# A change to a kernel

A Trainium2 kernel in raw Bass. Each change is traced through the code before it is run; then its result is given, and at the end why.

## The inputs

From the reference program:

~~~python
D_MODEL = 1024
BATCH = 1
SEQ = 2048
DEPTH = 2
RET_HEADS = 4
RET_QK_DIM = 64
RET_V_DIM = 128
RET_CHUNK = 128
MLA_HEADS = 4
MLA_Q_RANK = 384
MLA_KV_RANK = 256
MLA_NOPE_DIM = 128
MLA_ROPE_DIM = 64
MLA_V_DIM = 128
ATTN_BLOCK = 128
ROPE_DIM = 64
ROPE_BASE = 10000.0
CONV_WIDTH = D_MODEL
CONV_KERNEL = 31
EPS = 1e-6
RET_WIDTH = RET_HEADS * RET_V_DIM
MLA_WIDTH = MLA_HEADS * MLA_V_DIM
MIX_WIDTH = RET_WIDTH + MLA_WIDTH
EV_SPLITS = (RET_HEADS * RET_QK_DIM, RET_HEADS * RET_QK_DIM, RET_WIDTH, RET_WIDTH,
             MLA_Q_RANK, MLA_KV_RANK, MLA_ROPE_DIM, MLA_WIDTH)
EV_IN_WIDTH = 2 * RET_HEADS * RET_QK_DIM + 2 * RET_WIDTH + MLA_Q_RANK + MLA_KV_RANK + MLA_ROPE_DIM + MLA_WIDTH
OD_IN_WIDTH = 3 * CONV_WIDTH
N_EVEN = (DEPTH + 1) // 2
N_ODD = DEPTH // 2
kernel_name = 'hybrid_retention_mla_conformer_encoder'
~~~

The reference program's inputs, by name, type and shape:

~~~text
x: float32 [1, 2048, 1024]
c: float32 [1, 1024]
positions: int32 [1, 2048]
ada_w: float32 [2, 1024, 3072]
ada_b: float32 [2, 3072]
pre_g: float32 [2, 1024]
post_g: float32 [2, 1024]
ev_w_in: float32 [1, 1024, 2752]
ev_dec_f: float32 [1, 4]
ev_dec_b: float32 [1, 4]
ev_q_norm_g: float32 [1, 384]
ev_w_uq: float32 [1, 384, 768]
ev_kv_norm_g: float32 [1, 256]
ev_w_ukv: float32 [1, 256, 1024]
ev_w_out: float32 [1, 1024, 1024]
od_w_in: float32 [1, 1024, 3072]
od_b_in: float32 [1, 3072]
od_dw_w: float32 [1, 31, 1024]
od_dw_b: float32 [1, 1024]
od_ln_g: float32 [1, 1024]
od_ln_b: float32 [1, 1024]
od_w_out: float32 [1, 1024, 1024]
~~~

## The kernel

This version passes the check below. Parts that the changes do not touch are left out, as marked.

~~~python
import math
from contextlib import ExitStack
import concourse.bass as bass
from concourse import mybir
F32 = mybir.dt.float32
F32R = mybir.dt.float32r
I32 = mybir.dt.int32
ALU = mybir.AluOpType
ACT = mybir.ActivationFunctionType
AX = mybir.AxisListType
P = 128
D = 1024
S = 2048
NT = S // P
KD = D // P
EPS = 1e-6
H = 4
DK, DV = 64, 128
QR, KVR = 384, 256
NOPE, ROPE = 128, 64
HALF = ROPE // 2
TAPS = 31
PAD = TAPS // 2
RET_COLS = 2 * H * DK + 2 * H * DV
MLA_COLS = QR + KVR + ROPE + H * DV
SCALE = float(NOPE + ROPE) ** -0.5
BANK = 512
# ... lines 28 to 35 left out
R_END = R_DEC + 2 * H
RP_QF, RP_Q, RP_K, RP_V, RP_G, RP_ST = 0, 512, 768, 1024, 1536, 2048
# ... lines 38 to 43 stand in the diff
        self.spans = [list(x) for x in spans]
# ... lines 45 to 51 stand in the diff
        raise ValueError(f"no room for {name}: {self.spans}")
def hold(eng, st, sem, value):
    eng.wait_ge(sem, value)
    if not isinstance(value, int):
        eng.sem_inc(st.held, 1)
# ... lines 57 to 61 left out
    def sem(name):
        taken.append(nc.alloc_semaphore(name=name))
        return taken[-1]
    ctx.callback(end)
    return sem
def open_store(nc, ctx, early):
    st = Store()
    def sb(name, shape, dt=F32):
        return ctx.enter_context(nc.sbuf_tensor(name, shape, dt))
    def sb_early(name, shape, dt=F32):
        return early.enter_context(nc.sbuf_tensor(name, shape, dt))
    st.const = sb("const", [P, C_FWD])
    st.cols = sb("cols", [P, K_END])
    st.silu_c = sb("silu_c", [P, KD])
    st.gain = sb("gain", [P, 2, KD])
    st.shift = sb("shift", [P, 2, KD])
    st.gate = [sb("gate0", [P, D])]
    st.q_w = sb("q_w", [P, H, 2])
    st.k_w = sb("k_w", [P, H, 2])
    st.c_w = sb("c_w", [P, 2, H])
    st.held = ctx.enter_context(nc.semaphore("held"))
    st.neg_half = sb("neg_half", [P, 8])
    st.tail = sb("tail", [P, 8])
    st.cos = sb_early("cos", [P, NT, HALF])
    st.sin = sb_early("sin", [P, NT, HALF])
    st.table = sb_early("table", [P, C_END - C_FWD])
    st.decay = sb_early("decay", [P, H, P])
# ... lines 89 to 91 left out
    st.h_t = dram("h_t", [NT, P, D])
    st.ret_pack = dram("ret_pack", [NT, P, RP_END])
    st.mix = dram("mix", [S, D])
    st.q_t = dram("q_t", [H, P, S])
    st.k_t = dram("k_t", [H, P, S])
    st.qr_t = dram("qr_t", [H, ROPE, S])
    st.v = dram("v", [S, H * DV])
    st.mla_gate = dram("mla_gate", [S, H * DV])
    st.x1 = dram("x1", [S, D])
    st.conv = dram("conv", [KD, P, S])
    st.odd_gate = dram("odd_gate", [KD, P, S])
    return st
def setup(nc, st, const, cols, row, positions, turning, ada_w, layer, w, w_hi, w_raw, w_in, xt, x_pieces, xn, ps_h, spare):
    with ExitStack() as ctx:
        def sb(name, shape, dt=F32):
            return ctx.enter_context(nc.sbuf_tensor(name, shape, dt))
        sem = counters(nc, ctx)
# ... lines 109 to 113 left out
        low = sb("low", [P, 2 * H])
# ... lines 115 to 123 left out
        acc = spare[:, 0:2 * D]
        scale1 = sb("scale1", [P, KD])
        sq = acc[:, 0:D]
# ... lines 127 to 172 left out
        def _(act):
# ... lines 174 to 191 left out
            for k in range(KD // 2):
                at = slice(2 * k, 2 * k + 2), slice(0, BANK)
# ... lines 194 to 310 left out
def project_retention(nc, st, x, xt, xn, ps_h, w_hi, w_lo, w_raw, w_in, h_hi, h_lo, pack, ahead, ada_w):
    with ExitStack() as ctx:
        def sb(name, shape, dt=F32):
            return ctx.enter_context(nc.sbuf_tensor(name, shape, dt))
        sem = counters(nc, ctx)
# ... lines 316 to 326 left out
        def bank(name):
            return ctx.enter_context(nc.psum_tensor(name, [P, BANK], F32))
# ... lines 329 to 334 left out
        x_in = [sem(f"x_in{i}") for i in range(2)]
# ... lines 336 to 619 left out
def project_mla(nc, st, w_in, w_uq, w_ukv, first_raw, h_hi, h_lo, pack, in_raw, kr_keep, early, k_in, q_in):
    with ExitStack() as ctx:
        def sb(name, shape, dt=F32):
            return ctx.enter_context(nc.sbuf_tensor(name, shape, dt))
        sem = counters(nc, ctx)
# ... lines 625 to 627 left out
        CKV, MG = QR, QR + KVR + ROPE
        LORA = QR + KVR
# ... lines 630 to 648 left out
        ct_hi, ct_lo, kn, qn, turned = in_raw
# ... lines 650 to 654 left out
        def bank(name):
            return ctx.enter_context(nc.psum_tensor(name, [P, BANK], F32))
# ... lines 657 to 674 left out
        s_done = sem("s_done")
# ... lines 676 to 861 left out
        def _(dve):
# ... lines 863 to 943 left out
            for k in range(KD // 2):
                at = slice(2 * k, 2 * k + 2), slice(LORA, MG)
                dve.wait_ge(tail_hi, k + 1)
                dve.tensor_tensor(wi_lo[:, *at], wi_raw[:, *at], wi_hi[:, *at].bitcast(F32), ALU.subtract).then_inc(kr_lo, 1)
            for k in range(KD // 4, KD // 2):
                at = slice(2 * k, 2 * k + 2), slice(MG, MLA_COLS)
# ... lines 950 to 953 left out
        def _(pe):
# ... lines 955 to 991 left out
            def tile(t, s, pair):
                pe.wait_ge(lo_ready, t + 1)
                pe.wait_ge(kn_out, t)
                first = isinstance(t, int) and t == 0
# ... lines 996 to 1035 left out
                def up(dst, w_hi, w_lo, width, lo, n, nk, c0, done):
                    project(dst[:, 0:H * n].rearrange("p (h c) -> p h c", h=H),
                            lambda k: ct_hi[:, (c0 + k) * P:(c0 + k + 1) * P], lambda k: ct_lo[:, (c0 + k) * P:(c0 + k + 1) * P],
                            lambda k: part(w_hi, k, width, lo, n), lambda k: part(w_lo, k, width, lo, n), nk, done)
                up(ps_cq, ukv_hi, ukv_lo, NOPE + DV, 0, NOPE, KVR // P, QR // P, kn_done)
                up(ps_ckv, ukv_hi, ukv_lo, NOPE + DV, NOPE, DV, KVR // P, QR // P, v_done)
                pe.wait_ge(mg_out, t + 1)
                up(ps_mg, uq_hi, uq_lo, NOPE + ROPE, 0, NOPE, QR // P, 0, qn_done)
# ... lines 1044 to 1050 stand in the diff
        sem = counters(nc, ctx)
        QB = 4
        GQ = QB * P
        NG = H * S // GQ
        NK = S // P
        k_hi = [sb(f"k_hi{i}", [P, S], F32R) for i in range(2)]
        k_lo = [sb(f"k_lo{i}", [P, S], F32R) for i in range(2)]
        sb("before_early", [P, (early_at - nc.sbuf_base) // 4])
        assert nc.sbuf_base == early_at
        sb("early_place", [P, 5 * BANK])
        q_st, qr_st, *k_st = early
        k_st.append(sb("k_st3", [P, BANK]))
# ... lines 1063 to 1068 stand in the diff
        q_rot = [sb(f"q_rot{i}", [P, GQ], F32R) for i in range(2)]
        probs = [[sb(f"probs{i}{b}", [P, S]) for b in range(QB)] for i in range(2)]
# ... lines 1071 to 1074 left out
        gate = sb("gate_in", [P, QB, DV])
# ... lines 1076 to 1082 left out
        def bank(name):
            return ctx.enter_context(nc.psum_tensor(name, [P, BANK], F32))
# ... lines 1085 to 1090 left out
        klo_done = sem("klo_done")
# ... lines 1092 to 1094 left out
        q_ready = sem("q_ready")
        rot_hi = sem("rot_hi")
        rot_ready = sem("rot_ready")
        kr_hi = sem("kr_hi")
        kr_ready = sem("kr_ready")
        s_done = sem("scores_done")
# ... lines 1101 to 1104 left out
        pt_done = sem("pt_done")
# ... lines 1106 to 1109 left out
        inv_done = sem("inv_done")
        o_out = sem("o_out")
# ... lines 1112 to 1121 stand in the diff
        v_view = st.v.rearrange("(q b p) (h d) -> h q p b d", p=P, b=QB, d=DV)
        q_view = st.q_t.rearrange("h p (g t) -> h g p t", t=GQ)
        qr_view = st.qr_t.rearrange("h r (g t) -> h g r t", t=GQ)
        gate_view = st.mla_gate.rearrange("(g b p) (h d) -> h g p b d", p=P, b=QB, d=DV)
        mix_view = st.mix.rearrange("(g b p) (h d) -> h g p b d", p=P, b=QB, d=DV)
        ada_view = ada_w.rearrange("(k p) (a n) -> k a p n", p=P, a=2)
        def kr_rows(tensor, half, q, a):
            at = tensor[half * ROPE:(half + 1) * ROPE, q * BANK:(q + 1) * BANK]
# ... lines 1130 to 1149 left out
        def left_over(n, b, values, write):
            if b < 2:
                return (n - 2, NK - 6 + 4 * b) if write else None
# ... lines 1153 to 1160 stand in the diff
        def _(sp):
            def load_k(m4, q):
                sp.dma_start(k_st[q][:], k_view[m4 // QB][q]).then_inc(k_in[q], 16)
            def load_v(m4, q):
                sp.dma_start(v_st[q][:], v_view[m4 // QB][q]).then_inc(v_in[q], 16)
            def load_q(m):
                sp.dma_start(q_st[:], q_view[m // QB][m % QB]).then_inc(q_in, 16)
                sp.dma_start(qr_st[0:ROPE, :], qr_view[m // QB][m % QB]).then_inc(q_in, 16)
                sp.dma_start(qr_st[ROPE:P, :], qr_view[m // QB][m % QB]).then_inc(q_in, 16)
# ... lines 1170 to 1179 stand in the diff
                            sp.wait_ge(qlo_first, 1)
                        hold(sp, st, q_ready, n + 1)
                        hold(sp, st, rot_ready, n + 1)
# ... lines 1183 to 1194 left out
                    if b == 1 and write:
                        if not isinstance(n, int) or n > 2:
                            hold(sp, st, out_stored, 16 * (n - 2))
                        sp.dma_start(gate[:], gate_view[(n - 2) // QB][(n - 2) % QB]).then_inc(gate_in, 16)
# ... lines 1199 to 1210 stand in the diff
                act.wait_ge(k_in[q], 16 * (m + 1))
                act.activation(k_hi[sl][:, q * BANK:(q + 1) * BANK], k_st[q][:], ACT.Copy).then_inc(khi_done, 1)
            def exps(n, s, b, kb):
                if kb == 0:
                    act.wait_ge(bias_ready, 4 * n + b + 1)
                    if not isinstance(n, int) or n >= 2:
                        act.wait_ge(pt_done, 16 * (n - 1))
# ... lines 1218 to 1220 left out
            def turn_hi(m, kt):
                act.wait_ge(pt_done, 16 * m + kt + 1)
# ... lines 1223 to 1228 stand in the diff
                    for i in range(4):
                        if b > 0 and score:
                            exps(n, s, b - 1, i)
                        if b == 0 and values:
# ... lines 1233 to 1260 stand in the diff
                for a in range(2):
                    src = kr_keep[a * ROPE:(a + 1) * ROPE, 2 * q * P:2 * (q + 1) * P]
                    act.activation(kr_rows(kr_same, 0, q, a), src.rearrange("p (n t) -> p n t", t=P), ACT.Copy).then_inc(kr_hi, 1)
                    act.activation(kr_rows(kr_swap, 1, q, a), src.rearrange("p (n t) -> p n t", t=P), ACT.Copy).then_inc(kr_hi, 1)
# ... lines 1265 to 1267 left out
        def _(pool):
            def split_k(m, sl, q):
                hold(pool, st, khi_done, 4 * m + q + 1)
                c = slice(q * BANK, (q + 1) * BANK)
                pool.tensor_tensor(k_lo[sl][:, c], k_st[q][:], k_hi[sl][:, c].bitcast(F32), ALU.subtract).then_inc(klo_done, 1)
            def split_v(m, q):
                hold(pool, st, vhi_done, 4 * m + q + 1)
                c = slice(q * QB, (q + 1) * QB)
                pool.tensor_tensor(v_lo[:, c, :], v_st[q][:], v_hi[:, c, :].bitcast(F32), ALU.subtract).then_inc(vlo_done, 1)
            def split_q(m, sl):
                hold(pool, st, qhi_done, m + 1)
                pool.tensor_tensor(q_lo[sl][:], q_st[:], q_hi[sl][:].bitcast(F32), ALU.subtract).then_inc(q_ready, 1)
            def group(n, s, score, values, write):
                for b in range(QB):
# ... lines 1282 to 1286 left out
                    if b >= 2 and score:
                        split_v(n, b - 2)
# ... lines 1289 to 1297 stand in the diff
            over_groups(pool, group)
        @block.vector
        def _(dve):
# ... lines 1301 to 1305 left out
            def split_q(m, sl):
# ... lines 1307 to 1312 left out
                dve.tensor_tensor(q_rot[sl][ROPE:P, :], qr_st[ROPE:P, :], q_rot[sl][ROPE:P, :].bitcast(F32),
                                  ALU.subtract).then_inc(rot_ready, 1)
# ... lines 1315 to 1322 left out
            def turn_lo(m, kt):
                hold(dve, st, pthi_done, 16 * m + kt + 1)
                dve.tensor_tensor(pt_lo[kt % 4][:], ps_pt[kt % 2][:], pt_hi[kt % 4][:].bitcast(F32),
                                  ALU.subtract).then_inc(ptlo_done, 1)
            def group(n, s, score, values, write):
                for b in range(QB):
                    turned = turned_in(n, b, values, write)
                    late = left_over(n, b, values, write)
                    if b == 3 and score:
                        hold(dve, st, ada_in, 16 * (n + 1))
                        half = slice(s * 3 * D // 2, (s + 1) * 3 * D // 2)
                        if isinstance(n, int) and n < 2:
                            dve.tensor_scalar(acc[:, half], ada[:], st.silu_c[:, 0:1], None, ALU.mult).then_inc(acc_done, 1)
                        else:
                            hold(dve, st, acc_done, n - 1)
                            dve.scalar_tensor_tensor(acc[:, half], ada[:], st.silu_c[:, bass.ds(n // 2, 1)],
                                                     acc[:, half], ALU.mult, ALU.add).then_inc(acc_done, 1)
# ... lines 1340 to 1347 stand in the diff
                            turn_lo(turned[0], turned[1] + i - 2)
                        if b == 1 and i == 0 and values:
# ... lines 1350 to 1354 left out
                        split_v(n - 1, b + 2)
                    if b >= 2 and score:
# ... lines 1357 to 1365 stand in the diff
                        hold(dve, st, inv_done, n - 1)
                        for qb in range(QB):
                            ins = dve.scalar_tensor_tensor(gate[:, qb, :], ps_o[s][:, qb * P:(qb + 1) * P], inv[s][:, qb:qb + 1],
                                                           gate[:, qb, :], ALU.mult, ALU.mult)
# ... lines 1370 to 1372 left out
            dve.tensor_tensor(q_lo[0][:], q_st[:], q_hi[0][:].bitcast(F32), ALU.subtract).then_inc(qlo_first, 1)
            for q in range(QB):
                for a, (tensor, rows) in enumerate(((kr_same, 0), (kr_swap, 1))):
                    src = kr_keep[a * ROPE:(a + 1) * ROPE, 2 * q * P:2 * (q + 1) * P].rearrange("p (n t) -> p n t", t=P)
                    dve.wait_ge(kr_hi, 4 * q + 2 * a + 2)
                    high = kr_rows(tensor, rows, q, a).bitcast(F32)
                    dve.tensor_tensor(kr_rows(kr_same, 1, q, a), src, high, ALU.subtract).then_inc(kr_ready, 1)
                    dve.tensor_tensor(kr_rows(kr_swap, 0, q, a), src, high, ALU.subtract).then_inc(kr_ready, 1)
            over_groups(dve, group)
        @block.tensor
        def _(pe):
            def scores(n, s, b, kb):
                if b == 0:
                    pe.wait_ge(klo_done, 4 * n + kb + 1)
# ... lines 1387 to 1401 left out
            def turn(m, sl, kt):
# ... lines 1403 to 1408 left out
                mm.then_inc(pt_done, 1)
# ... lines 1410 to 1418 left out
            def group(n, s, score, values, write):
                for b in range(QB):
                    turned = turned_in(n, b, values, write)
                    def turn_next(i):
                        if turned:
                            turn(turned[0], s if b == 0 else 1 - s, turned[1] + i)
                    def values_next(d):
                        if turned and turned[1] + d >= 0:
                            values_of(turned[0], s if b == 0 else 1 - s, turned[1] + d)
                        elif b == 1 and write and d < 0:
                            values_of(n - 2, s, NK + d)
                    if score:
# ... lines 1431 to 1444 stand in the diff
                            mm = pe.transpose(ps_o[s][:, qb * P:(qb + 1) * P], o_t[:, qb * P:(qb + 1) * P], ident)
# ... lines 1446 to 1467 stand in the diff
        ps_x = ps_b[:, D:2 * D]
        wp_raw, wp_hi, wp_lo = wp
        row_in = sem("row_in")
        bias_in = sem("bias_in")
        bias_done = sem("bias_done")
        mod_turned = sem("mod_turned_e")
        mod_step = sem("mod_step")
        gate_done = sem("gate_done_e")
# ... lines 1476 to 1483 stand in the diff
        y_done = sem("y_done")
        ssy_done = sem("ssy_done")
# ... lines 1486 to 1497 left out
        ones = st.const[:, C_ONE:C_ONE + P]
        mix_tiles = st.mix.rearrange("(n p) d -> n p d", p=P)
# ... lines 1500 to 1505 stand in the diff
            with eng.Fori(1, NT // 2 - 2) as j:
                tile(2 * j + 1, 1, j, False, 3)
# ... lines 1508 to 1511 left out
        def _(sp):
            def load_mix(t, s):
                if not (isinstance(t, int) and t < 2):
                    hold(sp, st, m_turned, t - 1)
                sp.dma_start(mix[s][:], mix_tiles[t]).then_inc(mix_in[s], 16)
            def load_x(t, s):
                if isinstance(t, int) and t == 1:
                    sp.wait_ge(gate_done, 2)
                if not (isinstance(t, int) and t < 2):
                    hold(sp, st, x1_done, t - 1)
                sp.dma_start(xt[s][:], x_tiles[t]).then_inc(x_in[s], 16)
            def tile(t, s, pair, first, ahead):
                if ahead >= 2:
                    load_mix(t + 2, s)
                if ahead >= 1:
                    load_x(t + 1, 1 - s)
                if isinstance(t, int) and t == NT - 3:
                    sp.dma_start(wp_raw[:], wp_src).then_inc(wp_in, 16)
# ... lines 1530 to 1542 stand in the diff
        @block.scalar
        def _(act):
            def split_mix(t, s):
                act.wait_ge(m_turned, t + 1)
                if not (isinstance(t, int) and t < 2):
                    act.wait_ge(y_done, t - 1)
                act.activation(m_hi[s][:], ps_m[:], ACT.Copy).then_inc(mhi_done, 1)
            def next_norm(t, s):
                act.wait_ge(x1_done, t + 1)
                act.activation(sq, x1[s], ACT.Square, accum_out=ssx).then_inc(ssx_done, 1)
                act.wait_ge(rx_done, t + 1)
                act.wait_ge(x_turned, t)
                act.activation(xn[:], x1[s], ACT.Copy, scale=rx).then_inc(xn_done, 1)
# ... lines 1556 to 1581 left out
        def _(pool):
# ... lines 1583 to 1587 left out
            def tile(t, s, pair, first, ahead):
# ... lines 1589 to 1597 left out
                pool.tensor_tensor(x1[s], x1[s], xt[s][:], ALU.add).then_inc(x1_done, 1)
            over_tiles(pool, tile)
        @block.vector
        def _(dve):
            def split_mix(t, s):
# ... lines 1603 to 1616 stand in the diff
                    hold(dve, st, ssx_done, t - 1)
                    hold(dve, st, xn_done, t - 1)
                dve.scalar_tensor_tensor(x1[s], ps_y[s][:], ry, st.gate[0][:], ALU.mult, ALU.mult).then_inc(yn_done, 1)
            def reduce_mods(a):
# ... lines 1621 to 1631 stand in the diff
            dve.tensor_tensor(st.shift[:, 1, :], mods[:, 0:KD], st.cols[:, b0:b0 + KD], ALU.add)
            dve.tensor_tensor(scale1[:], mods[:, KD:2 * KD], st.cols[:, b0 + KD:b0 + 2 * KD], ALU.add).then_inc(mod_step, 1)
# ... lines 1634 to 1642 stand in the diff
        def _(pe):
            def turn_mix(t, s, pair):
                pe.wait_ge(mix_in[s], 16 * pair + 16)
                pe.wait_ge(mlo_done, t)
                for k in range(KD):
                    mm = pe.transpose(ps_m[:, k * P:(k + 1) * P], mix[s][:, k * P:(k + 1) * P], ident)
                mm.then_inc(m_turned, 1)
            def turn_next(t):
                pe.wait_ge(xn_done, t + 1)
                if isinstance(t, int) and t == 0:
                    pe.wait_ge(gate_ready, 2)
                pe.wait_ge(h_done, t)
                for k in range(KD):
                    mm = pe.transpose(ps_x[:, k * P:(k + 1) * P], xn[:, k * P:(k + 1) * P], ident)
                mm.then_inc(x_turned, 1)
            def tile(t, s, pair, first, ahead):
# ... lines 1659 to 1666 stand in the diff
                    c = slice(n * BANK, (n + 1) * BANK)
                    for k in range(KD):
                        hi, lo = m_hi[s][:, k * P:(k + 1) * P], m_lo[s][:, k * P:(k + 1) * P]
# ... lines 1670 to 1680 stand in the diff
                for k in range(KD):
                    m = a * KD + k
                    mm = pe.transpose(ps_x[:, k * P:(k + 1) * P], acc[:, m * P:(m + 1) * P], ident)
                mm.then_inc(mod_turned, 1)
            def spread(dst, row):
                for n in range(2):
# ... lines 1687 to 1698 stand in the diff
    with ExitStack() as ctx:
        def sb(name, shape, dt=F32):
            return ctx.enter_context(nc.sbuf_tensor(name, shape, dt))
        sem = counters(nc, ctx)
        TB = S // BANK
        HS = S // 2
# ... lines 1705 to 1719 left out
        HALF_READ = TB * LAST + 3 * TB // 2
        BEGINS = (8, 18, 28, 39, 50, 61, 73, 85)
# ... lines 1722 to 1728 stand in the diff
        product = [low.take(f"product{h}", [P, HS]) for h in range(2)]
        u = [high.take("u0", [P, S + 2 * PAD])]
        conv_g = high.take("conv_g", [P, S])
        conv_o = [low.take("conv_o0", [P, HS])[:], high.take("conv_o1", [P, HS])[:]]
        u.append(high.take("u1", [P, S + 2 * PAD]))
        gate = [st.gate[0][:, i * BANK:(i + 1) * BANK] for i in range(2)]
        ps = [ps_a[:, n * BANK:(n + 1) * BANK] for n in range(NB)]
        acc = [ps_b[:, h * HS:(h + 1) * HS] for h in range(2)]
# ... lines 1737 to 1754 left out
        gate_done = sem("gate_done_o")
# ... lines 1756 to 2017 left out
def odd_out(nc, st, w_raw, w_hi, w_lo, room, ps_a, ps_b, out):
    with ExitStack() as ctx:
        sb = room.take
        sem = counters(nc, ctx)
        vt = [sb(f"vt{i}", [P, KD, P]) for i in range(2)]
        gt = [sb(f"gt{i}", [P, KD, P]) for i in range(2)]
        xt = [sb(f"x_o{i}", [P, D]) for i in range(2)]
# ... lines 2025 to 2028 left out
        m_lo = [sb(f"mo_lo{i}", [P, KD, P], F32R) for i in range(2)]
# ... lines 2030 to 2035 left out
        ps_y = [ps_a[:, 0:D], ps_a[:, D:2 * D]]
# ... lines 2037 to 2041 left out
        x_in = [sem(f"xo_in{i}") for i in range(2)]
# ... lines 2043 to 2084 left out
            def load_x(t, s):
                sp.dma_start(xt[s][:], x1_tiles[t]).then_inc(x_in[s], 16)
# ... lines 2087 to 2193 left out
        def _(pe):
# ... lines 2195 to 2206 left out
            def tile(t, s, pair, ahead):
# ... lines 2208 to 2212 left out
                first = isinstance(t, int) and t == 0
# ... lines 2214 to 2261 left out
def hybrid_trunk(nc, consts, columns, rows, positions, x, ada_w, ev_w_in, ev_w_uq, ev_w_ukv, ev_w_out,
                 od_w_in, od_w_out, out):
    with ExitStack() as ctx:
        early = ExitStack()
# ... lines 2266 to 2271 stand in the diff
        for i in range(2):
            early_at = nc.sbuf_base
            pack.append(shared.enter_context(nc.sbuf_tensor(f"pack{i}", [P, RP_END], F32)))
        w1_hi_at = (nc.sbuf_base + 31) // 32 * 32
        w_hi = weights.enter_context(nc.sbuf_tensor("w1_hi", [P, KD, RET_COLS], F32R))
        w1_at = (nc.sbuf_base + 31) // 32 * 32
        w_lo = weights.enter_context(nc.sbuf_tensor("w1_lo", [P, KD, RET_COLS], F32R))
        w_raw = nc.alloc_sbuf_tensor_at("w1_raw", [P, KD, RET_COLS], F32, offset=w1_at)
        xt = weights.enter_context(nc.sbuf_tensor("xt", [P, 2, D], F32))
        xn = weights.enter_context(nc.sbuf_tensor("xn", [P, D], F32))
        ps_h = [weights.enter_context(nc.psum_tensor(f"ps_h{i}", [P, BANK], F32)) for i in range(2)]
        x_pieces = [x[(NT - 1 - i) * P:(NT - i) * P, :] for i in range(2)]
        w_in = [weights.enter_context(nc.semaphore(f"w1_in{j}")) for j in range(3)]
        half = NT * HALF
        def in_w1(name, at, shape, dt=F32):
# ... lines 2287 to 2292 left out
        kr_keep = raws.enter_context(nc.sbuf_tensor("kr_keep", [P, S // 2], F32, side="right"))
        first_raw = raws.enter_context(nc.sbuf_tensor("first_raw", [P, KD, lora], F32, side="right"))
        raw_at = nc.sbuf_top
        def in_raw(name, at, shape, dt=F32):
            return nc.alloc_sbuf_tensor_at(name, shape, dt, offset=raw_at + 4 * at)
        first_view = ev_w_in.rearrange("(k p) n -> p k n", p=P)
        ahead = [(first_raw[:, k:k + 4, :], first_view[:, k:k + 4, RET_COLS:RET_COLS + lora]) for k in (0, 4)]
# ... lines 2300 to 2304 left out
        first_in = [nc.alloc_sbuf_tensor_at(n, [P, BANK], F32, offset=early_at + 4 * BANK * i)
                    for i, n in enumerate(("q_st", "qr_st", "k_st0", "k_st1", "k_st2"))]
        k_in = [ctx.enter_context(nc.semaphore(f"k_in{i}")) for i in range(4)]
        q_in = ctx.enter_context(nc.semaphore("q_in"))
        project_mla(nc, st, ev_w_in, ev_w_uq, ev_w_ukv, first_raw, h_hi[::-1], h_lo[::-1], pack[::-1], back_in_raw, kr_keep, first_in, k_in, q_in)
        raws.close()
# ... lines 2311 to 2322 stand in the diff
        st.gate.append(nc.alloc_sbuf_tensor_at("gate1", [P, D], F32, offset=after_h))
        wp = [nc.alloc_sbuf_tensor_at(n, [P, KD, P], dt, offset=after_h + at * KB)
              for n, dt, at in (("wp_raw0", F32, 8), ("wp_hi0", F32R, 4), ("wp_lo0", F32R, 8))]
        wp_src = od_w_in.rearrange("(k p) (a c m) -> a c p k m", p=P, a=3, m=P)[1][0]
# ... lines 2327 to 2335 stand in the diff
        w_raw = nc.alloc_sbuf_tensor_at("w_last", w_place, F32, offset=h_at)[:, :, 0, :]
        w_lo = nc.alloc_sbuf_tensor_at("w_last_lo", w_place, F32R, offset=h_at)[:, :, 0, :]
        w_hi = nc.alloc_sbuf_tensor_at("w_last_hi", w_place, F32R, offset=base)[:, :, 0, :]
        low = Room(nc, (base + 64 * KB, h_at))
        high = Room(nc, (after_h + 12 * KB, end))
# ... lines 2341 to 2357 left out
~~~

## The check

Each version is built for the chip and then run in the instruction-level simulator with its race detector on. The run must end, and the outputs must be finite and agree with the reference within bounds. A version can fail by a data race, a semaphore race, a deadlock, NaN or inf, wrong values, a read of memory that it has not written, or a refusal by the build. The simulator fills memory that was never written with NaN and refuses most reads of bytes that still belong to an earlier tile. The race detector takes semaphore waits and drains, with what follows from them, as order. Queue order serves between TensorE's matmuls and transposes, except in the row-tile case below; on another engine it does not order a compute instruction's write after an earlier compute instruction's read, whatever the distance. It also counts as data races, when nothing orders them, two engines on one PSUM bank and 32-partition quadrant, reads included; two matmuls from different row tiles of one tiling mode into one bank and quadrant; and two Pool instructions in which different Q7 cores both read or both write the same 16 partitions, the cores being counted from each operand's start partition. A wait on an engine's compute instruction covers its earlier compute instructions. Most reads of SBUF or PSUM bytes last written under another tensor's name are refused, padding included.

## Change 1, to the kernel above

~~~diff
--- before.py
+++ after.py
@@ -38,6 +38,10 @@
 RP_END = 2560
 class Store:
     pass
+LINE = 512
+RESIDUE = 128
+def lined_up(at):
+    return at + (RESIDUE - at) % LINE
 class Room:
     def __init__(self, nc, *spans):
         self.nc = nc
@@ -45,7 +49,7 @@
     def take(self, name, shape, dt=F32):
         size = 4 * math.prod(shape[1:])
         for span in self.spans:
-            at = (span[0] + 31) // 32 * 32
+            at = lined_up(span[0]) if size >= LINE else (span[0] + 31) // 32 * 32
             if at + size <= span[1]:
                 span[0] = at + size
                 return self.nc.alloc_sbuf_tensor_at(name, shape, dt, offset=at)
@@ -1044,7 +1048,7 @@
                 up(ps_s, uq_hi, uq_lo, NOPE + ROPE, NOPE, ROPE, QR // P, 0, qr_done)
             over_tiles(pe, tile)
             turn_heads(NT - 1)
-def attention(nc, st, ada_w, acc, kr_keep, early_at, early, k_in, q_in, w_out, w_raw, w_lo):
+def attention(nc, st, ada_w, acc, kr_keep, early_at, early, k_in, q_in, w_out, w_raw, w_lo, mix, mix_in, xt, x, x_in, out_stored):
     with ExitStack() as ctx:
         def sb(name, shape, dt=F32):
             return ctx.enter_context(nc.sbuf_tensor(name, shape, dt))
@@ -1063,6 +1067,7 @@
         v_hi, v_lo = [sb(f"v_{x}", [P, NK, DV], F32R) for x in ("hi", "lo")]
         w_hi_at = (nc.sbuf_base + 31) // 32 * 32
         w_hi = nc.alloc_sbuf_tensor_at("wo_hi", [P, KD, D], F32R, offset=w_hi_at)
+        pieces = [(k, slice(n * BANK, (n + 1) * BANK)) for n in range(2) for k in range(KD)]
         kr_same, kr_swap = [sb(f"kr_{x}", [P, S], F32R) for x in ("same", "swap")]
         q_hi = [sb(f"q_hi{i}", [P, GQ], F32R) for i in range(2)]
         q_lo = [sb(f"q_lo{i}", [P, GQ], F32R) for i in range(2)]
@@ -1112,10 +1117,9 @@
         o_turned = sem("o_turned")
         gate_in = sem("gate_in_sem")
         out_ready = sem("out_ready")
-        out_stored = sem("out_stored")
         ada_in = sem("next_ada_in")
         acc_done = sem("acc_done")
-        wo_in = [sem(f"wo_in{k}") for k in range(KD)]
+        wo_in = [sem(f"wo_in{j}") for j in range(2 * KD)]
         wohi_done = sem("wohi_done")
         ident = st.const[:, C_ID:C_ID + P]
         k_view = st.k_t.rearrange("h p (q t) -> h q p t", t=BANK)
@@ -1153,8 +1157,12 @@
             return (n - 1, 4 * (b - 2) + 2) if values else None
         QUARTERS = ((0, 1), (2,), (3,), ())
         def w_steps(n, b):
-            at = {(NG, 1): 0, (NG, 2): 2, (NG, 3): 4, (NG + 1, 0): 6}.get((n, b) if isinstance(n, int) else None)
-            return [] if at is None else [at, at + 1]
+            at = {(NG, 1): 0, (NG, 2): 4, (NG, 3): 8, (NG + 1, 0): 12}.get((n, b) if isinstance(n, int) else None)
+            return [] if at is None else list(range(at, at + 4))
+        def w_rest(eng, j):
+            k, c = pieces[j]
+            eng.wait_ge(wohi_done, j + 1)
+            eng.tensor_tensor(w_lo[:, k, c], w_raw[:, k, c], w_hi[:, k, c].bitcast(F32), ALU.subtract)
         def last(n, k):
             return isinstance(n, int) and n + k >= NG
         @block.sync
@@ -1170,10 +1178,8 @@
             def group(n, s, score, values, write):
                 if isinstance(n, int) and n == NG:
                     sp.wait_ge(s_done, 16 * NG)
-                    for k in range(KD):
-                        if k == KD - 2:
-                            sp.wait_ge(pt_done, 16 * (NG - 1))
-                        sp.dma_start(w_raw[:, k, :], w_out[k * P:(k + 1) * P, :]).then_inc(wo_in[k], 16)
+                    for (k, c), arrived in zip(pieces[:KD], wo_in[:KD]):
+                        sp.dma_start(w_raw[:, k, c], w_out[k * P:(k + 1) * P, c]).then_inc(arrived, 16)
                 for b in range(QB):
                     if b == 0 and score and not last(n, 1):
                         if isinstance(n, int) and n == 0:
@@ -1199,12 +1205,21 @@
                     if b == 3 and write:
                         hold(sp, st, out_ready, n - 1)
                         sp.dma_start(mix_view[(n - 2) // QB + H][(n - 2) % QB], gate[:]).then_inc(out_stored, 16)
+                    if isinstance(n, int) and n == NG and b == 1:
+                        for (k, c), arrived in zip(pieces[KD:], wo_in[KD:]):
+                            sp.dma_start(w_raw[:, k, c], w_out[k * P:(k + 1) * P, c]).then_inc(arrived, 16)
+                        sp.wait_ge(q_ready, NG)
+                        sp.wait_ge(rot_ready, NG)
+                        sp.wait_ge(klo_done, 4 * NG)
+                        sp.wait_ge(out_stored, 16 * (NG - 3))
+                        for i in range(2):
+                            sp.dma_start(mix[i][:], st.mix[i * P:(i + 1) * P, :]).then_inc(mix_in[i], 16)
+                        sp.dma_start(xt[:], x[0:P, :]).then_inc(x_in, 16)
             load_k(0, QB - 1)
             for q in range(QB):
                 sp.wait_ge(klo_done, q + 1)
                 load_k(1, q)
             over_groups(sp, group)
-            sp.wait_ge(out_stored, 16 * NG)
         @block.scalar
         def _(act):
             def split_k(m, sl, q):
@@ -1223,6 +1238,15 @@
                 if not (isinstance(m, int) and 16 * m + kt < 4):
                     act.wait_ge(pv_done, 16 * m + kt - 3)
                 act.activation(pt_hi[kt % 4][:], ps_pt[kt % 2][:], ACT.Copy).then_inc(pthi_done, 1)
+            def w_piece(n, b, i):
+                for j in w_steps(n, b)[i:i + 1]:
+                    k, c = pieces[j]
+                    act.wait_ge(wo_in[j], 16)
+                    if j == 0:
+                        act.wait_ge(s_done, 16 * NG)
+                    if k == KD - 1:
+                        act.wait_ge(pt_done, 16 * (NG - 1))
+                    act.activation(w_hi[:, k, c], w_raw[:, k, c], ACT.Copy).then_inc(wohi_done, 1)
             def group(n, s, score, values, write):
                 for b in range(QB):
                     turned = turned_in(n, b, values, write)
@@ -1233,28 +1257,26 @@
                             exps(n - 1, 1 - s, 3, i)
                     late = left_over(n, b, values, write)
                     if late:
-                        turn_hi(late[0], late[1])
-                        turn_hi(late[0], late[1] + 1)
+                        for i in range(2):
+                            turn_hi(late[0], late[1] + i)
+                            w_piece(n, b, i)
                     if score and not last(n, 1):
                         if values and b == 0:
                             act.wait_ge(s_done, 16 * n)
                         for q in QUARTERS[b]:
                             split_k(n + 1, 1 - s, q)
                     if turned:
-                        turn_hi(turned[0], turned[1])
-                        turn_hi(turned[0], turned[1] + 1)
+                        for i in range(2):
+                            turn_hi(turned[0], turned[1] + i)
+                            w_piece(n, b, 2 + i)
                     if b == 1 and write:
                         act.wait_ge(pv_done, 16 * (n - 1))
                         if not isinstance(n, int) or n > 2:
                             act.wait_ge(o_turned, n - 2)
                         act.activation(o_t[:], ps_o[s][:], ACT.Copy).then_inc(o_out, 1)
-                    for k in w_steps(n, b):
-                        act.wait_ge(wo_in[k], 16)
-                        if k == 0:
-                            act.wait_ge(s_done, 16 * NG)
-                        if k == KD - 1:
-                            act.wait_ge(pt_done, 16 * (NG - 1))
-                        act.activation(w_hi[:, k, :], w_raw[:, k, :], ACT.Copy).then_inc(wohi_done, 1)
+                    if not turned:
+                        w_piece(n, b, 2)
+                        w_piece(n, b, 3)
             for q in range(QB):
                 if q < QB - 1:
                     split_k(0, 0, q)
@@ -1289,9 +1311,9 @@
                     if score and not last(n, 1):
                         if b == 1:
                             split_q(n + 1, 1 - s)
-                    for k in w_steps(n, b)[0::2]:
-                        pool.wait_ge(wohi_done, k + 1)
-                        pool.tensor_tensor(w_lo[:, k, :], w_raw[:, k, :], w_hi[:, k, :].bitcast(F32), ALU.subtract)
+                    for j in w_steps(n, b):
+                        if j % 4 != 3:
+                            w_rest(pool, j)
             pool.sem_inc(q_ready, 1)
             for q in range(QB):
                 split_k(0, 0, q)
@@ -1340,8 +1362,9 @@
                     for i in range(4):
                         if score:
                             block_max(n, b, i)
-                        if i < 2 and late:
-                            turn_lo(late[0], late[1] + i)
+                        if i == 0 and late:
+                            turn_lo(late[0], late[1])
+                            turn_lo(late[0], late[1] + 1)
                         if i == 3 and score:
                             block_bias(n, b)
                         if i >= 2 and turned:
@@ -1357,9 +1380,8 @@
                         split_v(n, b - 2)
                     if score and not last(n, 1) and b == 1:
                         split_q(n + 1, 1 - s)
-                    for k in w_steps(n, b)[1::2]:
-                        dve.wait_ge(wohi_done, k + 1)
-                        dve.tensor_tensor(w_lo[:, k, :], w_raw[:, k, :], w_hi[:, k, :].bitcast(F32), ALU.subtract)
+                    for j in w_steps(n, b)[3:]:
+                        w_rest(dve, j)
                     if b == 2 and write:
                         hold(dve, st, o_turned, n - 1)
                         hold(dve, st, gate_in, 16 * (n - 1))
@@ -1431,14 +1453,18 @@
                         scores(n, s, b, 0)
                         scores(n, s, b, 1)
                         scores(n, s, b, 2)
-                    turn_next(0)
-                    turn_next(1)
                     if score:
+                        turn_next(0)
+                        turn_next(1)
                         scores(n, s, b, 3)
-                    for d in range(-2, 2):
-                        values_next(d)
-                    turn_next(2)
-                    turn_next(3)
+                        for d in range(-2, 2):
+                            values_next(d)
+                        turn_next(2)
+                        turn_next(3)
+                    else:
+                        for i in range(4):
+                            turn_next(i)
+                            values_next(i - 2)
                     if b == 1 and write:
                         pe.wait_ge(o_out, n - 1)
                         for qb in range(QB):
@@ -1446,22 +1472,21 @@
                         mm.then_inc(o_turned, 1)
             over_groups(pe, group)
         return w_hi, w_hi_at
-def even_out(nc, st, x, acc, h_all, w_hi, w_lo, low, high, ps_a, ps_b, xn, xt1, wp, wp_src):
+def even_out(nc, st, x, acc, h_all, w_hi, w_lo, low, high, ps_a, ps_b, xn, xt1, wp, wp_src, mix, mix_in, xt0, x_in, out_stored):
     with ExitStack() as ctx:
         def sb(name, shape, dt=F32):
             return ctx.enter_context(nc.sbuf_tensor(name, shape, dt))
         sem = counters(nc, ctx)
-        mix = [low.take(f"mix_e{i}", [P, D]) for i in range(2)]
-        xt = [low.take("x_e0", [P, D]), xt1]
+        xt = [xt0, xt1]
         m_hi = [low.take(f"m_hi{i}", [P, D], F32R) for i in range(2)]
         m_lo0 = low.take("m_lo0", [P, D], F32R)
         ssy, msy, ry, ssx, msx, rx = small = [st.tail[:, i:i + 1] for i in range(6)]
+        sq = high.take("sq_e", [P, D])[:]
+        post_at = lined_up(high.spans[0][0])
+        post = nc.alloc_sbuf_tensor_at("post", [P, D], F32, offset=post_at)
+        m_lo = [m_lo0, high.take("m_lo1", [P, D], F32R)]
         scale1 = high.take("scale_e", [P, KD])
         mods = high.take("mods_e", [P, 2 * KD])
-        sq = high.take("sq_e", [P, D])[:]
-        post_at = (high.spans[0][0] + 31) // 32 * 32
-        post = nc.alloc_sbuf_tensor_at("post", [P, D], F32, offset=post_at)
-        m_lo = [m_lo0, high.take("m_lo1", [P, D], F32R)]
         x1 = [acc[:, i * D:(i + 1) * D] for i in range(2)]
         ps_y = [ps_a[:, 0:D], ps_b[:, 0:D]]
         ps_m = ps_a[:, D:2 * D]
@@ -1476,8 +1501,6 @@
         gate_ready = sem("gate_ready")
         wp_in = sem("wp0_in")
         wphi_done = sem("wp0hi_done")
-        mix_in = [sem(f"mix_in{i}") for i in range(2)]
-        x_in = [sem(f"xe_in{i}") for i in range(2)]
         m_turned = sem("m_turned")
         mhi_done = sem("mhi_done")
         mlo_done = sem("mlo_done")
@@ -1500,6 +1523,7 @@
         x_tiles = x.rearrange("(n p) d -> n p d", p=P)
         x1_tiles = st.x1.rearrange("(n p) d -> n p d", p=P)
         block = ctx.enter_context(nc.Block())
+        OUT_STORES = H * S // (4 * P)
         def over_tiles(eng, tile):
             for t in range(3):
                 tile(t, t % 2, t // 2, t == 0, 3)
@@ -1530,13 +1554,11 @@
                 if ahead >= 1:
                     hold(sp, st, x1_done, t + 1)
                     sp.dma_start(x1_tiles[t], x1[s]).then_inc(x1_stored[s], 16)
-            load_mix(0, 0)
             sp.dma_start(xn[0:1, :], st.rows[:, R_GATE:R_GATE + D]).then_inc(bias_in, 16)
             sp.dma_start(sq[0:1, :], st.rows[:, R_GATE + D:R_GATE + 2 * D]).then_inc(bias_in, 16)
-            load_mix(1, 1)
             sp.dma_start(post[:], st.rows[:, R_POST:R_POST + D].broadcast_to([P, D])).then_inc(row_in, 16)
             sp.dma_start(st.gate[1][:], st.rows[:, R_POST + D:R_POST + 2 * D].broadcast_to([P, D])).then_inc(row_in, 16)
-            load_x(0, 0)
+            sp.wait_ge(out_stored, 16 * OUT_STORES)
             over_tiles(sp, tile)
             sp.wait_ge(x1_stored[0], 16 * NT // 2)
             sp.wait_ge(x1_stored[1], 16 * (NT // 2 - 1))
@@ -1603,14 +1625,14 @@
                 hold(dve, st, mhi_done, t + 1)
                 dve.tensor_tensor(m_lo[s][:], ps_m[:], m_hi[s][:].bitcast(F32), ALU.subtract).then_inc(mlo_done, 1)
             def tile(t, s, pair, first, ahead):
+                if ahead:
+                    split_mix(t + 1, 1 - s)
+                else:
+                    return
                 if isinstance(t, int) and t == 1:
                     dve.wait_ge(gate_done, 2)
                     dve.wait_ge(row_in, 32)
                     dve.tensor_tensor(st.gate[1][:], ps_x, st.gate[1][:], ALU.mult).then_inc(gate_ready, 1)
-                if ahead:
-                    split_mix(t + 1, 1 - s)
-                else:
-                    return
                 hold(dve, st, ry_done, t + 1)
                 hold(dve, st, x1_stored[s], 16 * pair)
                 if not first:
@@ -1621,11 +1643,14 @@
                 dve.wait_ge(mod_turned, a + 1)
                 dve.tensor_reduce(mods[:, a * KD:(a + 1) * KD], ps_x.rearrange("p (k b) -> p k b", b=P), AX.X, ALU.add)\
                    .then_inc(mod_step, 1)
+            split_mix(0, 0)
             reduce_mods(0)
             dve.wait_ge(bias_in, 32)
             dve.tensor_tensor(st.gate[0][0:1, :], st.gate[0][0:1, :], xn[0:1, :], ALU.add).then_inc(bias_done, 1)
             dve.tensor_tensor(acc[0:1, 2 * D:3 * D], acc[0:1, 2 * D:3 * D], sq[0:1, :], ALU.add).then_inc(bias_done, 1)
-            split_mix(0, 0)
+            dve.wait_ge(gate_done, 1)
+            dve.wait_ge(row_in, 32)
+            dve.tensor_tensor(st.gate[0][:], ps_x, post[:], ALU.mult).then_inc(gate_ready, 1)
             reduce_mods(1)
             b0 = K_ADAB + 3 * KD
             dve.wait_ge(mod_step, 2)
@@ -1634,9 +1659,6 @@
             dve.wait_ge(mod_step, 3)
             dve.scalar_tensor_tensor(st.gain[:, 1, :], scale1[:], 1.0, st.cols[:, K_PRE + KD:K_PRE + 2 * KD],
                                      ALU.add, ALU.mult).then_inc(mod_step, 1)
-            dve.wait_ge(gate_done, 1)
-            dve.wait_ge(row_in, 32)
-            dve.tensor_tensor(st.gate[0][:], ps_y[1], post[:], ALU.mult).then_inc(gate_ready, 1)
             dve.wait_ge(gate_ready, 1)
             over_tiles(dve, tile)
         @block.tensor
@@ -1659,8 +1681,6 @@
                 if ahead:
                     turn_mix(t + 1, 1 - s, pair if s == 0 else pair + 1)
                 pe.wait_ge(mlo_done, t + 1)
-                if isinstance(t, int) and t == 1:
-                    pe.wait_ge(gate_ready, 1)
                 if not first:
                     pe.wait_ge(yn_done, t - 1)
                 for n in range(2):
@@ -1670,11 +1690,18 @@
                         pe.matmul(ps_y[s][:, c], lo, w_hi[:, k, c], start=k == 0, stop=False)
                         pe.matmul(ps_y[s][:, c], hi, w_lo[:, k, c], start=False, stop=False)
                         mm = pe.matmul(ps_y[s][:, c], hi, w_hi[:, k, c], start=False, stop=k == KD - 1)
+                    if first and n == 0:
+                        pe.wait_ge(mod_step, 1)
+                        pe.wait_ge(bias_done, 1)
+                        spread(ps_x, st.gate[0])
+                    if isinstance(t, int) and t == 1 and n == 0:
+                        pe.wait_ge(mod_step, 2)
+                        pe.wait_ge(bias_done, 2)
+                        spread(ps_x, acc[:, 2 * D:3 * D])
                 mm.then_inc(y_done, 1)
                 if first:
-                    pe.wait_ge(mod_step, 2)
-                    pe.wait_ge(bias_done, 2)
-                    spread(ps_x, acc[:, 2 * D:3 * D])
+                    pe.wait_ge(gate_ready, 1)
+                    turn_mods(1)
                 else:
                     turn_next(t - 1)
             def turn_mods(a):
@@ -1687,12 +1714,8 @@
                     c = slice(n * BANK, (n + 1) * BANK)
                     mm = pe.matmul(dst[:, c], ones, row[:, c], start=True, stop=True)
                 mm.then_inc(gate_done, 1)
+            turn_mix(0, 0, 0)
             turn_mods(0)
-            turn_mix(0, 0, 0)
-            pe.wait_ge(bias_done, 1)
-            spread(ps_y[1], st.gate[0])
-            pe.wait_ge(mod_step, 1)
-            turn_mods(1)
             over_tiles(pe, tile)
         return dict(y=ps_y[1], x1=x1[1], xt=xt1, xn=xn, ps_x=ps_x, small=small)
 def odd_in(nc, st, w_in, h_all, h_lo, h_hi, w_next, w_raw, w_hi, tail, low, high, ps_a, ps_b, wp):
@@ -1722,7 +1745,7 @@
         U_AT = (11, 10, 11, 13, 15, 18, 16)
         wp_raw, wp_hi, wp_lo = [[x] for x in wp]
         for i in range(1, 3):
-            at = (low.spans[0][0] + 31) // 32 * 32
+            at = lined_up(low.spans[0][0])
             wp_lo.append(low.take(f"wp_lo{i}", [P, KD, P], F32R))
             wp_raw.append(nc.alloc_sbuf_tensor_at(f"wp_raw{i}", [P, KD, P], F32, offset=at))
             wp_hi.append(low.take(f"wp_hi{i}", [P, KD, P], F32R))
@@ -2266,6 +2289,7 @@
         st = open_store(nc, ctx, early)
         st.rows = rows
         shared, weights, raws = ExitStack(), ExitStack(), ExitStack()
+        shared.enter_context(nc.sbuf_tensor("to_line", [P, (lined_up(nc.sbuf_base) - nc.sbuf_base) // 4], F32))
         h_hi = [shared.enter_context(nc.sbuf_tensor(f"h_hi{i}", [P, KD, P], F32R)) for i in range(2)]
         h_lo = [shared.enter_context(nc.sbuf_tensor(f"h_lo{i}", [P, KD, P], F32R)) for i in range(2)]
         pack = []
@@ -2311,12 +2335,20 @@
         shared.close()
         early.close()
         KB = 1024
-        base = (nc.sbuf_base + 31) // 32 * 32
+        ctx.enter_context(nc.sbuf_tensor("to_line2", [P, (lined_up(nc.sbuf_base) - nc.sbuf_base) // 4], F32))
+        base = nc.sbuf_base
         with ExitStack() as modulation:
             acc = modulation.enter_context(nc.sbuf_tensor("mod_acc", [P, 3 * D], F32, side="right"))
             acc_at, end = nc.sbuf_top, nc.sbuf_top + 12 * KB
             w_raw, w_lo = [nc.alloc_sbuf_tensor_at(n, [P, KD, D], dt, offset=base) for n, dt in (("wo_raw", F32), ("wo_lo", F32R))]
-            w_hi, w_hi_at = attention(nc, st, ada_w[1], acc, kr_keep, early_at, first_in, k_in, q_in, ev_w_out, w_raw, w_lo)
+            low = Room(nc, (base + 32 * KB, base + 48 * KB))
+            mix = [low.take(f"mix_e{i}", [P, D]) for i in range(2)]
+            xt0 = low.take("x_e0", [P, D])
+            mix_in = [ctx.enter_context(nc.semaphore(f"mix_in{i}")) for i in range(2)]
+            x_in = [ctx.enter_context(nc.semaphore(f"xe_in{i}")) for i in range(2)]
+            out_stored = ctx.enter_context(nc.semaphore("out_stored"))
+            w_hi, w_hi_at = attention(nc, st, ada_w[1], acc, kr_keep, early_at, first_in, k_in, q_in, ev_w_out, w_raw, w_lo,
+                                      mix, mix_in, xt0, x, x_in[0], out_stored)
         h_at = w_hi_at + 32 * KB
         after_h = h_at + 64 * KB
         h_all = nc.alloc_sbuf_tensor_at("h_all", [P, KD, S], F32, offset=h_at)
@@ -2327,9 +2359,9 @@
         xn = nc.alloc_sbuf_tensor_at("xn_e", [P, D], F32, offset=acc_at - 4 * KB)
         xt1 = nc.alloc_sbuf_tensor_at("x_e1", [P, D], F32, offset=acc_at + 8 * KB)
         ps_a, ps_b = [ctx.enter_context(nc.psum_tensor(n, [P, 4 * BANK], F32)) for n in ("ps_a", "ps_b")]
-        low = Room(nc, (base + 32 * KB, w_hi_at))
+        low = Room(nc, (low.spans[0][0], w_hi_at))
         high = Room(nc, (after_h + 12 * KB, acc_at - 4 * KB))
-        tail = even_out(nc, st, x, acc, h_all, w_hi, w_lo, low, high, ps_a, ps_b, xn, xt1, wp, wp_src)
+        tail = even_out(nc, st, x, acc, h_all, w_hi, w_lo, low, high, ps_a, ps_b, xn, xt1, wp, wp_src, mix, mix_in, xt0, x_in, out_stored)
         h_lo = nc.alloc_sbuf_tensor_at("h_left", [P, KD, S], F32R, offset=h_at)
         h_hi = nc.alloc_sbuf_tensor_at("ho_hi", [P, KD, S], F32R, offset=base)
         w_place = [P, KD, 2, D]
~~~

### Trace

1. Hunks in order.
   - `Room.take`: offsets become 128 mod 512 for sizes of 512 bytes or more.
   - `attention`: new arguments; `pieces`, 16 half-rows of w_out; `wo_in` becomes 16 semaphores; `out_stored` moves outside.
   - `w_steps`, `w_rest`: four pieces per step.
   - SP: w_raw loaded in two halves; at n = 16, b = 1 `mix[0]`, `mix[1]` and `xt` are prefetched; the closing `out_stored` wait is removed.
   - ACT: `w_piece` is interleaved with `turn_hi`. Pool and DVE share `w_rest`. DVE `turn_lo` of `late` moves to i == 0. PE interleaves turn and values when there is no score.
   - `even_out`: mix and x0 are handed in; the `high` takes are reordered; the DVE and PE start-up is reordered; `spread` targets ps_x.
   - `odd_in`: `lined_up` for wp_raw. `hybrid_trunk`: pads, early `low`, outer semaphores.

2. Layout. Is 32..44 KB above `base` free when prefetched? k_hi and k_lo take 32 KB, then `before_early`, 10 KB of early tensors, and 2 KB of k_st3. cos, sin and decay are 2048 bytes each, h_hi and h_lo 16 KB, pack0 10 KB, so early_at is at least base + 32 KB, since both ends are lined up alike. k_st3 ends at early_at + 12 KB, so x_e0 ends at or before v_hi. The prefetch covers only the pad `before_early`, q_st, qr_st and k_st.

3. Are those readers done? k_st is read by ACT and then Pool; `sp.wait_ge(klo_done, 4 * NG)` is 64 = 16 x 4, and Pool waited on khi_done. q_st: `q_ready` reaches 16 with the initial increment. qr_st: `rot_ready` reaches 16, one per group as `hold(sp, st, rot_ready, n + 1)` uses it. All were raised by group 15. Closed.

4. Does DRAM `mix` hold rows 0..255? These are g = 0, written for n - 2 = 0, 4, 8, 12. The 13th store raises out_stored to 208 = 16 * (16 - 3). The Trainium skill's DMA page warns that two DMAs in flight may share a semaphore falsely. Before each gate load after the first SP executes `hold(sp, st, out_stored, 16 * (n - 2))`, which at n = 16 is 224 with 14 stores issued, so nothing is mixed. Closed.

5. w pieces. At (16,1) j = 0..3, (16,2) 4..7, (16,3) 8..11, (17,0) 12..15. `late` at (16,1) is (14,14), at (16,2) (15,2), at (16,3) (15,6), at (17,0) (15,10) with write true, so `w_piece` 0 and 1 run; 2 and 3 run in either branch of `turned`. wohi_done counts j + 1 in order. The second DMA half is issued at (16,1), before ACT needs wo_in[8] at (16,3). Columns of the halves are disjoint, so w_lo over w_raw does not meet later loads. k = 7 over probs waits `pt_done, 16 * (NG - 1)`. Operands stay SBUF, 128 partitions from 0. Closed.

6. PE order without scores. At (16,0), assuming turned (14,12): turns 12, 13, 14, 15 with values 10, 11, 12, 13 between. Turn 14 needs ptlo 12; ACT makes hi 10, 11, 12, 13 in order, and hi 12 needs values 8, done. At (16,1): turn 0, values 14, turn 1, values 15. At (17,1) turned is empty and d = -2, -1 still give values 14, 15. No cycle. DVE's double `turn_lo` at i == 0 needs hi values whose pv_done came in the previous b. Closed.

7. even_out ordering, deadlock side. PE: turn_mix(0), turn_mods(0), tile 0: turn_mix(1) waits mlo_done 1, raised by the DVE's first `split_mix(0, 0)`. After n = 0: mod_step 1, bias_done 1, spread into ps_x. DVE then passes `gate_done, 1`, raises gate_ready 1, and PE runs turn_mods(1). Tile 1: mod_step 2, bias_done 2, second spread; DVE tile 1 waits gate_done 2. SP's load_mix(2) precedes the load_x(1) that waits gate_done 2. No cycle is seen, and ps_x banks change hands only behind waits. ps_y[1] no longer holds the spread, so the removed gate_ready wait is not missed.

8. What did the moved `split_mix(0, 0)` order before? Formerly the DVE ran both bias additions and then split_mix(0), so PE's `mlo_done` wait, and hence y_done 1, covered the read of `sq[0:1, :]` in
`dve.tensor_tensor(acc[0:1, 2 * D:3 * D], acc[0:1, 2 * D:3 * D], sq[0:1, :], ALU.add)`.
Now split_mix(0) comes first. In tile 0 PE waits only `pe.wait_ge(bias_done, 1)`, which is the xn addition. PE's bias_done 2 wait is in tile 1. So y_done 1 does not cover the read of sq. An ACT write of sq behind y_done 1 alone would be unordered.

9. Who writes sq then? `next_norm` writes it behind x1_done, which follows DVE tile 0; that is safe. The square of y that feeds `ssy` stands in omitted lines; sq is the only printed scratch named for squares. The gap is plain, its user is not printed.

10. The removed SP wait. The last store of `gate_in` (n = 17, b = 3) may be in flight when even_out starts. SP fills xn, sq, post and gate1 before `sp.wait_ge(out_stored, 16 * OUT_STORES)`; DVE writes m_lo1 behind mhi_done 2, which needs mix_in[1], filled in attention. Neither stands behind an `out_stored` wait for that store.

11. Does gate_in overlap them? From w_hi_at: kr 16 KB, q 12 KB, probs 64 KB, so 92 KB, then four omitted lines, then gate_in (2 KB). sq is at 108..112, post 112..116, m_lo1 in the same place as post. pt_hi and pt_lo, as `pt_hi[kt % 4]` with 512 columns each, would be 16 KB, giving 108; v_st of 8 KB would give 116. The first would overlap; the omitted lines decide, and 28 KB or more before gate_in would clear it. Whether the Block's end waits for a DMA in flight is not printed; the semaphore wait that did is gone.

12. Space: low takes 12 KB from base + 44 KB and ends below w_hi_at at base + 60 KB or more; high changes by less than a line. New names mix and x_e0 are written by DMA before being read, under those names. Closed.

13. Weighing. Numbers, counts and deadlock paths close. Two orders are in doubt: y_done 1 no longer covers the second bias addition's read of sq, and the last gate_in store is awaited only after writes to memory that plausibly overlaps it. Both would appear as unordered accesses to SBUF, at the start of even_out. Each rests partly on omitted lines, so the forecast is a data race with moderate confidence.

Verdict before the run: it fails with a data race (chance of passing: 42 in 100).

### Result

The version passed the check.

## Why change 1 passed

A near version failed with a semaphore race:

~~~text
SemaphoreRace: Activation (I-4852) waits for semaphore $146 wo_in0 >= 16, which can be met by SP (I-4041) (incremented it to 16) and also by SP (I-4051) (incremented it to 32): on hardware the wait may pass after either.
~~~

From that version to this one:

~~~diff
--- before.py
+++ after.py
@@ -1120,5 +1120,5 @@
         ada_in = sem("next_ada_in")
         acc_done = sem("acc_done")
-        wo_in = [sem(f"wo_in{k}") for k in range(KD)]
+        wo_in = [sem(f"wo_in{j}") for j in range(2 * KD)]
         wohi_done = sem("wohi_done")
         ident = st.const[:, C_ID:C_ID + P]
@@ -1179,6 +1179,6 @@
                 if isinstance(n, int) and n == NG:
                     sp.wait_ge(s_done, 16 * NG)
-                    for k, c in pieces[:KD]:
-                        sp.dma_start(w_raw[:, k, c], w_out[k * P:(k + 1) * P, c]).then_inc(wo_in[k], 16)
+                    for (k, c), arrived in zip(pieces[:KD], wo_in[:KD]):
+                        sp.dma_start(w_raw[:, k, c], w_out[k * P:(k + 1) * P, c]).then_inc(arrived, 16)
                 for b in range(QB):
                     if b == 0 and score and not last(n, 1):
@@ -1207,6 +1207,6 @@
                         sp.dma_start(mix_view[(n - 2) // QB + H][(n - 2) % QB], gate[:]).then_inc(out_stored, 16)
                     if isinstance(n, int) and n == NG and b == 1:
-                        for k, c in pieces[KD:]:
-                            sp.dma_start(w_raw[:, k, c], w_out[k * P:(k + 1) * P, c]).then_inc(wo_in[k], 16)
+                        for (k, c), arrived in zip(pieces[KD:], wo_in[KD:]):
+                            sp.dma_start(w_raw[:, k, c], w_out[k * P:(k + 1) * P, c]).then_inc(arrived, 16)
                         sp.wait_ge(q_ready, NG)
                         sp.wait_ge(rot_ready, NG)
@@ -1242,5 +1242,5 @@
                 for j in w_steps(n, b)[i:i + 1]:
                     k, c = pieces[j]
-                    act.wait_ge(wo_in[k], 16 * (j // KD + 1))
+                    act.wait_ge(wo_in[j], 16)
                     if j == 0:
                         act.wait_ge(s_done, 16 * NG)
~~~

The change splits each 128-row block of `w_out` into two half-width loads, 16 in all, and SP issues them in two batches of 8. The second batch goes out at group `NG`, `b == 1`. No printed SP wait between the batches requires the first to have landed, so both loads of one `k` can be in flight together.

The near version gave both loads of a `k` the same `wo_in[k]`, and ACT waited for `16 * (j // KD + 1)`. The message names that case: the wait `wo_in0 >= 16` can be met by SP I-4041 or by SP I-4051. In that version only pieces 0 and 8, both with `k` = 0, increment `wo_in0`.

The passing version allocates `[sem(f"wo_in{j}") for j in range(2 * KD)]`. It pairs pieces with semaphores through `zip(pieces[:KD], wo_in[:KD])` and `zip(pieces[KD:], wo_in[KD:])`, and waits `act.wait_ge(wo_in[j], 16)`. Each semaphore then has exactly one incrementing DMA, so 16 means piece `j` has landed.

The rule comes from the check's message. The Trainium skill's DMA page agrees: when two in-flight DMAs share a semaphore, early engine completions of the later one can fill the count of the earlier. Before the change, each of the `KD` semaphores also served one DMA, a whole 128-row block.

The trace in hindsight. Step 5 went past the decisive place. It traced `wohi_done` and recorded that the second half is issued at (16,1), but never asked which DMA can raise `wo_in[j]`. The printed `2 * KD` allocation and the two `zip` lines close that. Step 4 applied the right skill warning, but only to `out_stored`.

Step 13 turned two unclosed questions into a forecast. Step 8 found that `y_done` 1 no longer covers the read of `sq[0:1, :]`, yet step 9 had no early writer: the printed `next_norm` writes `sq` only after `x1_done`. Step 11 placed `gate_in` with assumed sizes for omitted buffers, and left open what a block's end orders. Neither question was carried to a pair of conflicting accesses. The passing version has both altered orders and the checker reported no race; which omitted fact protects them is not printed, and a chip was not run.

Step 5 also skipped the dropped `sp.wait_ge(pt_done, 16 * (NG - 1))`. `w_raw` covers the 32 KB of `k_hi` and `k_lo`, which `s_done` at `16 * NG` already releases.

To carry over. When a load is split into pieces that can be in flight together, check that each piece a consumer waits for separately has its own completion semaphore, or that the later DMA is issued only after the earlier wait has passed or after the increments it counts have arrived.
